# A change to a kernel

A Trainium2 kernel in raw Bass for eight cores. Each change is traced through the code before it is run; then its result is given, and at the end why.

## The inputs

From the reference program:

~~~python
D_MODEL = 1024
BATCH = 1
SEQ = 512
DEPTH = 1
N_MIXERS = 3
HEAD_DIM = 64
N_HEADS = D_MODEL // HEAD_DIM
Q_DIM = N_HEADS * HEAD_DIM
Q_BLOCK = 128
ALIBI_MAX = 8.0
NORM_EPS = 1e-6
NEG_BIG = -1e30
FORCE_SCORE = 1e4
NSA_KV_HEADS = 4
NSA_GROUP = N_HEADS // NSA_KV_HEADS
NSA_KV_DIM = NSA_KV_HEADS * HEAD_DIM
CMP_BLOCK = 32
CMP_STRIDE = 16
CMP_HIDDEN = 256
SEL_BLOCK = 64
N_SELECT = 16
NSA_WINDOW = 512
NSA_IN = Q_DIM + 6 * NSA_KV_DIM + 3 * N_HEADS
SWA_KV_HEADS = 2
SWA_GROUP = N_HEADS // SWA_KV_HEADS
SWA_KV_DIM = SWA_KV_HEADS * HEAD_DIM
SWA_WINDOW = 128
SWA_IN = Q_DIM + 2 * SWA_KV_DIM
FOX_HEADS = N_HEADS
FOX_IN = 3 * Q_DIM + FOX_HEADS
D_FF = 2816
CONV_WIDTH = 3
N_NSA_LAYERS = (DEPTH - 0 + N_MIXERS - 1) // N_MIXERS
N_SWA_LAYERS = (DEPTH - 1 + N_MIXERS - 1) // N_MIXERS
N_FOX_LAYERS = (DEPTH - 2 + N_MIXERS - 1) // N_MIXERS
kernel_name = 'hybrid_nsa_swa_fox_convglu'
_drawn_inputs = setup_inputs
def setup_inputs(seed: int = 0) -> dict:
    key = jax.random.key(seed)
    k = jax.random.split(key, 20)
    def dense(kk, shape, fan_in):
        return jax.random.normal(kk, shape, jnp.float32) * fan_in ** -0.5
    def gain(kk, shape):
        return 1.0 + 0.05 * jax.random.normal(kk, shape, jnp.float32)
    return {
        'x': jax.random.normal(k[0], (BATCH, SEQ, D_MODEL), jnp.float32),
        'attn_norm': gain(k[1], (DEPTH, D_MODEL)),
        'mlp_norm': gain(k[2], (DEPTH, D_MODEL)),
        'final_norm': gain(k[3], (D_MODEL,)),
        'nsa_w_in': dense(k[4], (N_NSA_LAYERS, D_MODEL, NSA_IN), D_MODEL),
        'nsa_cmp_pos': 0.1 * jax.random.normal(k[5], (N_NSA_LAYERS, 2, CMP_BLOCK, HEAD_DIM), jnp.float32),
        'nsa_cmp_w1': dense(k[6], (N_NSA_LAYERS, 2, CMP_BLOCK * HEAD_DIM, CMP_HIDDEN), CMP_BLOCK * HEAD_DIM),
        'nsa_cmp_w2': dense(k[7], (N_NSA_LAYERS, 2, CMP_HIDDEN, HEAD_DIM), CMP_HIDDEN),
        'nsa_w_out': dense(k[8], (N_NSA_LAYERS, Q_DIM, D_MODEL), Q_DIM),
        'swa_w_in': dense(k[9], (N_SWA_LAYERS, D_MODEL, SWA_IN), D_MODEL),
        'swa_sinks': 0.5 * jax.random.normal(k[10], (N_SWA_LAYERS, N_HEADS), jnp.float32),
        'swa_w_out': dense(k[11], (N_SWA_LAYERS, Q_DIM, D_MODEL), Q_DIM),
        'fox_w_in': dense(k[12], (N_FOX_LAYERS, D_MODEL, FOX_IN), D_MODEL),
        'fox_f_bias': jax.random.uniform(k[13], (N_FOX_LAYERS, FOX_HEADS), jnp.float32, minval=2.0, maxval=5.0),
        'fox_w_out': dense(k[14], (N_FOX_LAYERS, Q_DIM, D_MODEL), Q_DIM),
        'mlp_w_up': dense(k[15], (DEPTH, D_MODEL, 2 * D_FF), D_MODEL),
        'mlp_conv_w': dense(k[16], (DEPTH, CONV_WIDTH, 2 * D_FF), CONV_WIDTH),
        'mlp_conv_b': 0.02 * jax.random.normal(k[17], (DEPTH, 2 * D_FF), jnp.float32),
        'mlp_w_down': dense(k[18], (DEPTH, D_FF, D_MODEL), D_FF),
    }
def setup_inputs(seed=0):
    import zlib
    import numpy as np
    out = dict(_drawn_inputs(seed))
    spreads = {}
    factors = {'mlp_conv_b': 4.121}
    for name, (base, spread) in spreads.items():
        noise = np.random.default_rng([zlib.crc32(name.encode()), seed]).standard_normal(out[name].shape)
        drawn = base * np.exp(spread * noise) if base else spread * noise
        out[name] = __import__('jax').numpy.asarray(drawn.astype(out[name].dtype))
    for name, factor in factors.items():
        out[name] = (out[name] * factor).astype(out[name].dtype)
    return out
~~~

## The kernel

This version passes the check below. Parts that the changes do not touch are left out, as marked.

~~~python
from contextlib import ExitStack
import numpy as np
import concourse.bass as bass
from concourse import mybir
F32 = mybir.dt.float32
F32R = mybir.dt.float32r
ALU = mybir.AluOpType
ACT = mybir.ActivationFunctionType
AX = mybir.AxisListType.X
CORES = 8
P = 128
T = 512
D = 1024
KT = D // P
TB = T // P
HD = 64
HEADS = D // HD
GROUPS = 4
R = HEADS // GROUPS
KV = GROUPS * HD
COL_KC, COL_VC, COL_KS, COL_VS, COL_KW, COL_VW, COL_GATE = (D + n * KV for n in range(7))
GATES = 3 * HEADS
CMP, STRIDE = 32, 16
NC = T // STRIDE
TP = T + CMP // 2
CJ = CMP * HD // P
HID = 256
HH = HID // P
FF = 2816
FT = FF // P
TAPS = 3
EPS = 1e-6
SCALE = HD ** -0.5
MASKED = 1e32
GELU_C = 0.7978845608028654
OWN = T // CORES
HALO = TAPS - 1
Q = OWN + HALO
Q0 = T - Q
PAIRS = GROUPS // 2
TILES = GROUPS * R * OWN // P
UNITS = TILES + 1
HROWS = HEADS * HALO
GQ = R * Q
BRANCHES = 2
N_KCVC = 0
N_Q = N_KCVC + GROUPS
N_KS = N_Q + KT
N_KW = N_KS + PAIRS
N_V = N_KW + PAIRS
N_W1 = N_V + 4
N_OUT = N_W1 + 2 * CJ // 4
N_UP = N_OUT + KT
N_DOWN = N_UP + 2 * FT
N_END = N_DOWN + FT
SPLIT = [n for n in range(N_W1) if not N_Q <= n < N_KS]
WHOLE = [n for n in range(N_END) if n not in SPLIT]
CHUNK = 4
CHUNK_BLOCKS = [CHUNK] * (FT // CHUNK) + [FT % CHUNK]
CHUNKS = len(CHUNK_BLOCKS)
SIDES = 2
DH, DQ = D // 2, D // 4
HTOK = 32
SPAIRS = 2 * PAIRS * BRANCHES
PROBS = 2 * SPAIRS + 1
BROWS = BRANCHES * HROWS
BIASES = 4
DVE_CHUNK = 3
DVE_TILES = {0: (0, 3), 1: (3, 6), 2: (6, 8)}
WARM = 18
HALO_PLACE = SPAIRS
T_ORDER = list(range(SPAIRS)) + [PROBS - 1] + list(range(SPAIRS, PROBS - 1)) + list(range(PROBS, PROBS + 3))
COPIES_ACT, COPIES_DVE = (PROBS + 3) // 2 + 1, (PROBS + 3) // 2 + GROUPS - 1
W1_PLACES = [1, 3, 5, 8, 10, 13, 14, 15]
RING = 10
SPLIT_RING = 3
LATE_C2, LATE_PARTS, LATE_KEYS, LATE_FIRST, LATE_LAST, LATE_HALF = 4, 2 * SPLIT_RING, 4, 4, 1, 2
LATE_EARLY = LATE_C2 + LATE_PARTS + LATE_KEYS + LATE_FIRST + LATE_HALF
LATE = LATE_EARLY + LATE_LAST + LATE_HALF
def chunk_tiles(c):
    return CHUNK_BLOCKS[c] * SIDES
def up_tile(c, k):
    w = CHUNK_BLOCKS[c] * P * SIDES
    return N_UP + sum(CHUNK_BLOCKS[:c]) * SIDES + k * w // D, k * w % D
N_HALO = up_tile(DVE_CHUNK, 0)[0]
def last_up_tile(c):
    return up_tile(c, KT - 1)[0]
def convs(c):
    return SIDES * sum(CHUNK_BLOCKS[:c + 1])
V_AGAIN, V_MGAIN = 0, KT
V_POS = 2 * KT
V_TAP = V_POS + 2 * CJ
V_CB = V_TAP + TAPS * 2 * FT
V_END = V_CB + 2 * FT
C_DIST, C_DISTH = 0, T
C_BC = 2 * T
C_SLOPE = C_BC + UNITS * NC
C_VALID = C_SLOPE + UNITS
C_HALO = C_VALID + UNITS
C_HEAD = C_HALO + 1
C_END = C_HEAD + HEADS
def tile_places():
    table = [(n % RING, n - RING if n >= RING else None) for n in range(N_W1 + RING)]
    free = [(RING + s, None) for s in range(LATE_EARLY)] + [(table[n][0], n) for n in range(N_W1, N_OUT)]
    free += [(RING + s, None) for s in range(LATE_EARLY, LATE)]
    for n in range(N_END - len(table)):
        if n >= len(free):
            used = N_OUT + n - (LATE + N_OUT - N_W1)
            free.append((table[used][0], used))
        table.append(free[n])
    return table
PLACES = tile_places()
def slot_of(n):
    return PLACES[n]
def fills(n):
    s, before = slot_of(n)
    return 1 if before is None else 1 + fills(before)
def split_index(n):
    return SPLIT.index(n)
def unit_of(n):
    p, r = divmod(n, 4)
    return p // 2, p % 2, r // 2, r % 2
def build(nc):
    x_d = nc.dram_tensor("xT", [KT, P, T], F32, kind="ExternalInput").ap()
    xq_d = nc.dram_tensor("x_own", [P, DH], F32, kind="ExternalInput").ap()
    xh_d = nc.dram_tensor("x_halo", [P, DQ], F32, kind="ExternalInput").ap()
    w_d = nc.dram_tensor("weights", [N_END, P, D], F32, kind="ExternalInput").ap()
    vec_d = nc.dram_tensor("vectors", [P, V_END], F32, kind="ExternalInput").ap()
    tab_d = nc.dram_tensor("positions", [P, C_END], F32, kind="ExternalInput").ap()
    wg_d = nc.dram_tensor("w_gate", [P, KT, GATES], F32, kind="ExternalInput").ap()
    w2k_d = nc.dram_tensor("w2_k", [P, HH, P], F32, kind="ExternalInput").ap()
    w2v_d = nc.dram_tensor("w2_v", [P, HH, HD], F32, kind="ExternalInput").ap()
    fg_d = nc.dram_tensor("final_gain", [P, DH], F32, kind="ExternalInput").ap()
    out_d = nc.dram_tensor("out", [P, DH], F32, kind="ExternalOutput").ap()
    with ExitStack() as ctx:
        place = [(nc.sbuf_base + 31) // 32 * 32]
        def size(shape):
            n = 4
            for s in shape[1:]:
                n *= s
            return (n + 31) // 32 * 32
        def at(off, name, shape, dt=F32):
            assert off + size(shape) <= nc.sbuf_usable_end, (name, off)
            return nc.alloc_sbuf_tensor_at(name, shape, dt, offset=off)
        def sb(name, shape, dt=F32):
            off = place[0]
            place[0] = off + size(shape)
            return at(off, name, shape, dt)
        def sem(name):
            return ctx.enter_context(nc.semaphore(name))
# ... lines 151 to 153 left out
        x1, x1h = sb("x1", [P, DH]), sb("x1h", [P, DQ])
# ... lines 155 to 158 left out
        sumsq, meansq, rstd_tok = sb("sumsq", [P, TB + 6]), sb("meansq", [P, TB + 5]), sb("rstd_tok", [P, TB + 5])
# ... lines 160 to 176 left out
        xT = at(off, "xT_s", [P, KT, T])
# ... lines 178 to 183 left out
        result, sq1 = at(off + 3 * size([P, KT, Q]), "result", [P, DH]), at(off + 3 * size([P, KT, Q]) + DH * 4, "sq1", [P, DH])
# ... lines 185 to 191 left out
        sq = at(off, "sq", [P, KT, T])
# ... lines 193 to 200 left out
        after = [off]
        def late_sb(name, shape, dt=F32):
            after[0] += size(shape)
            assert after[0] <= off + size([P, BRANCHES, TB, GROUPS, GQ])
            return at(after[0] - size(shape), name, shape, dt)
        aT = late_sb("aT", [P, FT, OWN])
# ... lines 207 to 209 left out
        fgain = late_sb("fgain", [P, DH])
# ... lines 211 to 214 left out
        slots = [sb(f"slot{s}", [P, D]) for s in range(RING)]
# ... lines 216 to 220 left out
        bank = [ctx.enter_context(nc.psum_tensor(f"bank{n}", [P, 512], F32)) for n in range(8)]
        sc, tr = bank[4:6], bank[6:8]
# ... lines 223 to 226 left out
        own_in, fgain_in = sem("own_in"), sem("fgain_in")
        const_ready, mean_done, rstd_done = sem("const_ready"), sem("mean_done"), sem("rstd_done")
        blk_done, bias_done, p_scaled = sem("blk_done"), sem("bias_done"), sem("p_scaled")
        sq_done, sq_added = sem("sq_done"), sem("sq_added")
        conv0, u_factor_done = sem("conv0"), sem("u_factor_done")
        own_out, rows_made, rows_ready, uh_copied, uhT_done = sem("own_out"), sem("rows_made"), sem("rows_ready"), sem("uh_copied"), sem("uhT_done")
        hT_h_done, wh_done, hq_done = sem("hT_h_done"), sem("wh_done"), sem("hq_done")
        row_done, q_copied, gate_copied = sem("row_done"), sem("q_copied"), sem("gate_copied")
        q_done, gate_tanh, exp_done, gel_tanh = sem("q_done"), sem("gate_tanh"), sem("exp_done"), sem("gel_tanh")
        v_done, pt_act, g_tanh, c_exp = sem("v_done"), sem("pt_act"), sem("g_tanh"), sem("c_exp")
        c2_shifted = sem("c2_shifted")
        x1_squared, halo_mult, halo_summed = sem("x1_squared"), sem("halo_mult"), sem("halo_summed")
        uT_done, a_high, y_copied, x2_squared = sem("uT_done"), sem("a_high"), sem("y_copied"), sem("x2_squared")
        dve_low, hT_done, diag_step, diag_done = sem("dve_low"), sem("hT_done"), sem("diag_step"), sem("diag_done")
        c2_done, k_done = sem("c2_done"), sem("k_done")
        gate_step, gates_done, masked = sem("gate_step"), sem("gates_done"), sem("masked")
        gel_copied, gel_step, gel_done, cmp_done = sem("gel_copied"), sem("gel_step"), sem("gel_done"), sem("cmp_done")
        gel_turned, gelT_done = sem("gel_turned"), sem("gelT_done")
        recip_done, rs_done, pt_dve = sem("recip_done"), sem("rs_done"), sem("pt_dve")
        c_step, c_shifted, c_scaled = sem("c_step"), sem("c_shifted"), sem("c_scaled")
        oT_even, oT_odd, x1_done, hT2_done = sem("oT_even"), sem("oT_odd"), sem("x1_done"), sem("hT2_done")
        u_copied, conv1, conv_done, silu_done = sem("u_copied"), sem("conv1"), sem("conv_done"), sem("silu_done")
        act_done, aT_done, y_added, x2_done, out_done = (
            sem("act_done"), sem("aT_done"), sem("y_added"), sem("x2_done"), sem("out_done"))
        ms_ready, row_ready, v_ready = sem("ms_ready"), sem("row_ready"), sem("v_ready")
        split_used, whole = sem("split_tiles_used"), sem("whole_tiles_used")
        gate_ready, gates_ready, qT_ready = sem("gate_ready"), sem("gates_ready"), sem("qT_ready")
        scores_ready, cmp_ready, tr_ready, o_ready = sem("scores_ready"), sem("cmp_ready"), sem("tr_ready"), sem("o_ready")
        comp_ready = sem("comp_ready")
        hT2_ready, uT_ready = sem("hT2_ready"), sem("uT_ready")
        block = ctx.enter_context(nc.Block())
        def wait_tile(eng, n):
            eng.wait_ge(slot_in[slot_of(n)[0]], 16 * fills(n))
        def wait_low(eng, i):
            eng.wait_ge(dve_low, i + 1)
        def wait_used(eng, n):
            if n in SPLIT:
                eng.wait_ge(split_used, split_index(n) + 1)
            else:
                eng.wait_ge(whole, WHOLE.index(n) + 1)
        def rows(unit):
            return slice(0, HROWS) if unit == TILES else slice(0, P)
        def halo_cols(g):
            return slice(g * R * HALO, (g + 1) * R * HALO)
        def half(g):
            return slice(HD * (g % 2), HD * (g % 2) + HD)
        def channel(c, side, b):
            return side * FT + CHUNK * c + b
        def slope(unit, r):
            return tab[r, C_SLOPE + unit:C_SLOPE + unit + 1]
        def score_rows(n):
            return slice(0, BROWS) if n == PROBS - 1 else slice(0, P)
        def bank_t(n):
            return (sc[0], sc[1], tr[0], tr[1])[n % 4]
        def score_bank(n):
            return (tr[0], tr[1], sc[0], sc[1])[n % 4]
        def pt_unit(eng, copy, place_, done):
# ... lines 284 to 288 left out
            elif n == PROBS - 1:
                src = src[:, 0:TB * BROWS].rearrange("p (k b g c) -> p b k g c", k=TB, b=BRANCHES, g=GROUPS)
                for b in range(BRANCHES):
                    copy(pt[:, b, :, :, R * OWN:GQ], src[:, b]).then_inc(done, 1)
            elif n < PROBS + 2:
                i = n - PROBS
                copy(pc_T[:, i * P:i * P + P], src[:, 0:P]).then_inc(done, 1)
            else:
                for g in range(GROUPS):
                    r = slice(NC * g, NC * g + NC)
                    copy(pc_T[r, R * OWN:GQ], src[r, halo_cols(g)]).then_inc(done, 1)
        def o_copy(g, copy, done):
            js, src = slice(R * (g // 2), R * (g // 2) + R), bank[g // 2][half(g), :]
            copy(oT[half(g), js, HALO:Q], src[:, 0:R * OWN].rearrange("p (j t) -> p j t", t=OWN)).then_inc(done, 1)
            copy(oT[half(g), js, 0:HALO], src[:, R * OWN:GQ].rearrange("p (j t) -> p j t", t=HALO)).then_inc(done, 1)
        @block.sync
        def _(sp):
            def x_block(k):
                sp.dma_start(xT[:, k, :], x_d[k]).then_inc(x_in[k], 16)
            sp.dma_start(slots[0][:, 0:DH], w_d[0, :, 0:DH]).then_inc(first_in, 16)
            x_block(0)
            sp.dma_start(slots[0][:, DH:D], w_d[0, :, DH:D]).then_inc(slot_in[0], 16)
            x_block(1)
            for n in range(1, N_END):
                s, before = slot_of(n)
                if 2 <= n <= KT // 2:
                    sp.wait_ge(x_in[2 * n - 3], 16)
                if before in SPLIT:
                    wait_low(sp, split_index(before))
                elif before is not None:
                    wait_used(sp, before)
                    if N_HALO <= before < N_HALO + KT:
                        sp.wait_ge(halo_mult, HALO * (before - N_HALO + 1))
                elif s == RING:
                    sp.wait_ge(blk_done, 4 * GROUPS)
                elif s == RING + LATE_C2:
                    wait_used(sp, N_V + 3)
                elif s == RING + LATE_C2 + LATE_PARTS:
                    sp.wait_ge(masked, PROBS)
                elif s == RING + LATE_C2 + LATE_PARTS + LATE_KEYS:
                    sp.wait_ge(tr_ready, SPAIRS)
                elif s == RING + LATE_EARLY - LATE_HALF:
                    wait_used(sp, N_W1 + 3)
                elif s == RING + LATE_EARLY:
                    sp.wait_ge(tr_ready, PROBS)
                elif s == RING + LATE_EARLY + LATE_LAST:
                    wait_used(sp, N_OUT - 1)
                sp.dma_start(slots[s][:, :], w_d[n]).then_inc(slot_in[s], 16)
                if n < KT // 2:
                    x_block(2 * n)
                    x_block(2 * n + 1)
                if n == N_V:
                    sp.dma_start(x1[:, :], xq_d).then_inc(own_in, 16)
                    sp.dma_start(x1h[:, :], xh_d).then_inc(own_in, 16)
                if n == N_DOWN:
                    sp.wait_ge(o_ready, PAIRS)
                    sp.dma_start(fgain[:, :], fg_d).then_inc(fgain_in, 16)
            sp.wait_ge(out_done, 1)
            sp.dma_start(out_d, result[:, :]).then_inc(stored, 16)
            sp.wait_ge(stored, 16)
        @block.gpsimd
        def _(pool):
# ... lines 351 to 373 left out
            def root(n, cols_):
                pool.wait_ge(mean_done, n + 1)
                g_.tensor_tensor(rstd_tok[:, cols_], meansq[:, cols_], half_pow[:, cols_], ALU.pow).then_inc(rstd_done, 1)
            def bias_unit(i):
                if i >= BIASES:
                    pool.wait_ge(masked, 4 * ((i - BIASES) // 2 + 1))
                if i < TILES:
                    h, pr, e = i // 4, i // 2 % 2, i % 2
                    unit, r, c = 4 * h + 2 * e + pr, slice(0, P), C_DIST
                else:
                    unit, r, c = TILES, slice(0, BROWS), C_DISTH
                g_.tensor_scalar(bias[r, i % BIASES, :], tab[r, c:c + T], slope(unit, r), 1.0, ALU.mult, ALU.mult).then_inc(bias_done, 1)
# ... lines 386 to 398 left out
            def scale(n):
                r = score_rows(n)
                g_.tensor_scalar(prob[r, n, :], prob[r, n, :], rs[r, n:n + 1], 1.0, ALU.mult, ALU.mult).then_inc(p_scaled, 1)
            def conv_begin(c):
                pool.wait_ge(uT_done, c + 1)
                if c >= 2:
                    pool.wait_ge(act_done, c - 1)
                for side in range(SIDES):
                    for b in range(CHUNK_BLOCKS[c]):
                        m = channel(c, side, b)
                        g_.tensor_scalar(conv[:, c % 2, side, b, :], uT[:, c % 2, side, b, HALO:Q], vec[:, V_TAP + 2 * 2 * FT + m:V_TAP + 2 * 2 * FT + m + 1],
                                         vec[:, V_CB + m:V_CB + m + 1], ALU.mult, ALU.add).then_inc(conv0, 1)
            pool.wait_ge(hT_done, KT)
            pool.wait_ge(dve_low, 2)
            g_.tensor_tensor(hq[:, :, :], xT[:, :, T - P:T], vec[:, V_AGAIN:V_AGAIN + KT].unsqueeze(2).broadcast_to([P, KT, P]), ALU.mult).then_inc(hq_done, 1)
            root(0, slice(0, TB + 2))
            pool.wait_ge(tab_in, 16)
# ... lines 416 to 426 left out
            pool.wait_ge(rstd_done, 2)
            g_.tensor_copy(u_factor[:, 0:1], rstd_tok[:, TB + 2:TB + 3]).then_inc(u_factor_done, 1)
            g_.tensor_tensor(u_factor[:, 1:2], rstd_tok[:, TB + 3:TB + 4], tab[:, C_HALO:C_HALO + 1], ALU.mult).then_inc(u_factor_done, 1)
            for c in range(CHUNKS):
                conv_begin(c)
            root(2, slice(TB + 4, TB + 5))
        @block.scalar
        def _(act):
# ... lines 435 to 437 left out
            a.activation(table_first[:, :], ones[:, 0:1], ACT.Copy)
            def high(i):
                n = SPLIT[i]
                wait_tile(act, n)
                if i >= SPLIT_RING:
                    act.wait_ge(split_used, i - SPLIT_RING + 1)
                a.activation(wh[:, i % SPLIT_RING, :], slots[slot_of(n)[0]][:, :], ACT.Copy).then_inc(wh_done, 1)
            def highs(first, end):
                for i in range(first, end):
                    high(i)
            def copy(dst, src):
                return a.activation(dst, src, ACT.Copy)
            def exp(n):
                r = score_rows(n)
                act.wait_ge(masked, n + 1)
                a.activation(prob[r, n, :], prob[r, n, :], ACT.Exp, scale=-1.0, bias=mn[r, n:n + 1], accum_out=sums[r, n:n + 1]).then_inc(exp_done, 1)
            def exps(first, end):
                for n in range(first, end):
                    exp(n)
            i_ks, i_kw, i_v = (split_index(n) for n in (N_KS, N_KW, N_V))
            act.wait_ge(first_in, 16)
            a.activation(wh[:, 0, 0:DH], slots[0][:, 0:DH], ACT.Copy).then_inc(first_high, 1)
            act.wait_ge(vec_in, 16)
            for k in range(KT):
                act.wait_ge(x_in[k], 16)
                a.activation(hT_h[:, k, :], xT[:, k, :], ACT.Identity, scale=vec[:, V_AGAIN + k:V_AGAIN + k + 1]).then_inc(hT_h_done, 1)
                if k == 0:
                    wait_tile(act, 0)
                    a.activation(wh[:, 0, DH:D], slots[0][:, DH:D], ACT.Copy).then_inc(wh_done, 1)
                if k in (1, 3):
                    high(k // 2 + 1)
            high(3)
            a.dma_start(wg[:, :, :], wg_d).then_inc(wg_in, 16)
            a.dma_start(tab[:, :], tab_d).then_inc(tab_in, 16)
            a.dma_start(w2k[:, :, :], w2k_d).then_inc(w2_in, 16)
            a.dma_start(w2v[:, :, :], w2v_d).then_inc(w2_in, 16)
            for k in range(KT):
                a.activation(sq[:, k, :], xT[:, k, :], ACT.Square).then_inc(sq_done, 1)
            high(i_ks)
            act.wait_ge(row_ready, 1)
            copy(rstd[:, :], sc[1][:, :]).then_inc(row_done, 1)
            highs(i_ks + 1, i_ks + 2)
            high(i_kw)
            act.wait_ge(rstd_done, 1)
            wait_used(act, N_KS - 1)
            a.activation(q_tok[:, :], tr[0][:, :], ACT.Identity, scale=rstd_tok[:, TB:TB + 1]).then_inc(q_copied, 1)
            a.activation(qh_tok[:, :], tr[1][:, 0:DQ], ACT.Identity, scale=rstd_tok[:, TB + 1:TB + 2]).then_inc(q_copied, 1)
            act.wait_ge(gate_ready, 1)
            a.activation(gate_tok[:, :], sc[0][:, GATES:2 * GATES], ACT.Identity, scale=rstd_tok[:, TB - 1:TB]).then_inc(gate_copied, 1)
            act.wait_ge(c2_done, 2 * GROUPS)
            for c in range(2):
                copy(c2[c][HD:P, :, 0:T - 1], c2[c][0:HD, :, 1:T]).then_inc(c2_shifted, 1)
            high(i_kw + 1)
            act.wait_ge(const_ready, 17)
            act.wait_ge(qT_ready, 2)
            a.activation(qT[:, :, :].rearrange("p (e k) t -> p k e t", e=2), tr[0][:, :].rearrange("p (k e t) -> p k e t", e=2, t=OWN),
                         ACT.Copy, scale=-SCALE).then_inc(q_done, 1)
# ... lines 495 to 509 left out
            def gelu_tanh(c):
                act.wait_ge(gel_step, 3 * c + 3)
                a.activation(gel2[:, c, :], gel2[:, c, :], ACT.Tanh, scale=GELU_C).then_inc(gel_tanh, 1)
            high(i_v + 3)
            def v_tokens(t):
                if t < TB - 1:
                    act.wait_ge(v_ready, t + 1)
                else:
                    wait_used(act, N_V + 3)
                a.activation(v[:, t, :], bank[t][:, :], ACT.Identity, scale=rstd_tok[:, t:t + 1]).then_inc(v_done, 1)
            exps(0, 12)
            v_tokens(0)
# ... lines 522 to 541 left out
            act.wait_ge(x1_done, 1)
            a.activation(sq1[:, :], x1[:, :], ACT.Square, accum_out=sumsq[:, TB + 2:TB + 3]).then_inc(x1_squared, 1)
            act.wait_ge(x1_done, 2)
            a.activation(sq1h[:, :], x1h[:, :], ACT.Square, accum_out=sumsq[:, TB + 3:TB + 4]).then_inc(x1_squared, 1)
            def u_copy(c):
                w = CHUNK_BLOCKS[c] * P
                wait_used(act, last_up_tile(c))
                if c == 0:
                    act.wait_ge(u_factor_done, 2)
                if c >= 2:
                    act.wait_ge(uT_ready, c - 1)
                a.activation(u_tok[:, c % 2, 0:w], bank[c % 2][:, 0:w], ACT.Identity, scale=u_factor[:, 0:1]).then_inc(u_copied, 1)
                if c == DVE_CHUNK:
                    act.wait_ge(halo_summed, 1)
                a.activation(uh_tok[:, c % 2, 0:w // 2], bank[2 + c % 2][:, 0:w // 2], ACT.Identity, scale=u_factor[:, 1:2]).then_inc(uh_copied, 1)
            def gate_silu(c):
                act.wait_ge(conv_done, convs(c))
                n = CHUNK_BLOCKS[c]
                a.activation(th[:, c % 2, 0:n, :], conv[:, c % 2, 1, 0:n, :], ACT.Tanh, scale=0.5).then_inc(g_tanh, 1)
            def channels_first(c):
                n = CHUNK_BLOCKS[c]
                act.wait_ge(uT_ready, c + 1)
                if c >= 2:
                    act.wait_ge(conv_done, convs(c - 2))
                copy(uT[:, c % 2, :, 0:n, HALO:Q], tr[0][:, 0:n * P].rearrange("p (b s t) -> p s b t", b=n, s=SIDES)).then_inc(uT_done, 1)
# ... lines 567 to 578 left out
        def _(dve):
            v_ = nc.vector
            def gain(col):
                return vec[:, col:col + 1]
            def lows(*which):
                for i in which:
                    r = i % SPLIT_RING
                    dve.wait_ge(wh_done, i + 1)
                    v_.tensor_tensor(wl[:, r, :], slots[slot_of(SPLIT[i])[0]][:, :], wh[:, r, :].bitcast(F32), ALU.subtract).then_inc(dve_low, 1)
# ... lines 588 to 628 left out
            def keys(b, h):
                wait_used(dve, (N_KS, N_KW)[b] + h)
                v_.tensor_tensor(kT[b][:, h, :], bank[2 * b + h][:, :], rstd[:, :], ALU.mult).then_inc(k_done, 1)
# ... lines 632 to 650 left out
            def masks(first, end):
                for n in range(first, end):
                    r, i = score_rows(n), 2 * (n // 4) + n % 2
                    dve.wait_ge(scores_ready, n // 2 + 1)
                    dve.wait_ge(bias_done, i + 1)
                    v_.tensor_tensor_reduce(prob[r, n, :], score_bank(n)[r, :], bias[r, i % BIASES, :], 1.0, 10 * MASKED, ALU.add, ALU.min,
                                            mn[r, n:n + 1]).then_inc(masked, 1)
# ... lines 658 to 671 left out
            def gelu_begin(c):
                x_, y_ = gel_tok[:, c, :], gel2[:, c, :]
                wait_used(dve, N_W1 + 4 * c + 3)
                v_.tensor_copy(x_, bank[2 * c][:, 0:HID]).then_inc(gel_copied, 1)
                dve.wait_ge(gel_copied, c + 1)
                v_.tensor_tensor(y_, x_, x_, ALU.mult).then_inc(gel_step, 1)
                dve.wait_ge(gel_step, 3 * c + 1)
                v_.tensor_scalar(y_, y_, 0.044715, 1.0, ALU.mult, ALU.add).then_inc(gel_step, 1)
                dve.wait_ge(gel_step, 3 * c + 2)
                v_.tensor_tensor(y_, y_, x_, ALU.mult).then_inc(gel_step, 1)
            def gelu_end(c):
                x_, y_ = gel_tok[:, c, :], gel2[:, c, :]
                dve.wait_ge(gel_tanh, c + 1)
                v_.tensor_scalar(y_, y_, 0.5, 0.5, ALU.mult, ALU.add).then_inc(gel_done, 1)
                dve.wait_ge(gel_done, 2 * c + 1)
                v_.tensor_tensor(x_, y_, x_, ALU.mult).then_inc(gel_done, 1)
            def gel_channels(c):
                dve.wait_ge(gel_turned, c + 1)
                v_.tensor_copy(gel[:, c, :, :], bank[2 * c + 1][:, 0:HID].rearrange("p (h n) -> p h n", h=HH)).then_inc(gelT_done, 1)
# ... lines 691 to 707 left out
            def c_wait(n):
                dve.wait_ge(c_step, n)
            def by_group(z):
                return z.rearrange("p (h e r) n -> p h e r n", h=PAIRS, e=2)
            def by_heads(z):
                return z.rearrange("p (r h e) n -> p h e r n", h=PAIRS, e=2)
            dve.wait_ge(comp_ready, 1)
            bc = tab[:, C_BC:C_BC + TILES * NC].rearrange("p (u n) -> p u n", n=NC)
            for e in range(2):
                v_.tensor_tensor(by_heads(pc[:, 0:TILES, :])[:, :, e], bank[e][:, 0:TILES * NC // 2].rearrange("p (h r n) -> p h r n", h=PAIRS, n=NC),
                                 by_group(bc)[:, :, e], ALU.add).then_inc(c_step, 1)
            v_.tensor_tensor(pc[0:HROWS, TILES, :], bank[0][0:HROWS, TILES * NC:UNITS * NC], tab[0:HROWS, C_BC + TILES * NC:C_BC + UNITS * NC],
                             ALU.add).then_inc(c_step, 1)
            c_wait(3)
            v_.tensor_reduce(mn_c[:, :], pc[:, :, :], AX, ALU.min).then_inc(c_step, 1)
# ... lines 723 to 725 left out
            dve.wait_ge(c_exp, 1)
            v_.tensor_reduce(sums_c[:, :], pc[:, :, :], AX, ALU.add).then_inc(c_step, 1)
            c_wait(5)
            v_.reciprocal(rs_c[:, :], sums_c[:, :]).then_inc(c_step, 1)
# ... lines 730 to 750 left out
            dve.wait_ge(own_out, 1)
            v_.tensor_tensor(x1[:, :], sc[0][:, :], x1[:, :], ALU.add).then_inc(x1_done, 1)
            dve.wait_ge(hT2_ready, 1)
            mgain = vec[:, V_MGAIN:V_MGAIN + KT]
            v_.tensor_tensor(hT2[:, :, :].rearrange("p (h k) t -> p h k t", h=2), tr[0][:, :].rearrange("p (k h t) -> p h k t", h=2, t=OWN),
                             mgain.rearrange("p (h k) -> p h k", h=2).unsqueeze(3).broadcast_to([P, 2, KT // 2, OWN]), ALU.mult).then_inc(hT2_done, 1)
            wait_used(dve, N_UP - 1)
            v_.tensor_tensor(x1h[:, :], sc[1][:, 0:DQ], x1h[:, :], ALU.add).then_inc(x1_done, 1)
            dve.wait_ge(hT2_ready, 2)
            v_.tensor_tensor(hT2h[:, :, :].rearrange("p (q k) t -> p q k t", q=4), tr[1][:, 0:DQ].rearrange("p (k q t) -> p q k t", q=4, t=HTOK),
                             mgain.rearrange("p (q k) -> p q k", q=4).unsqueeze(3).broadcast_to([P, 4, KT // 4, HTOK]), ALU.mult).then_inc(hT2_done, 1)
            dve.wait_ge(rows_ready, 1)
            v_.tensor_scalar(meansq[:, TB + 2:TB + 4], sc[1][:, DQ:DQ + 2], 1.0 / D, EPS, ALU.mult, ALU.add).then_inc(mean_done, 1)
            def conv_halo(c):
                n = CHUNK_BLOCKS[c]
                dve.wait_ge(uT_ready, c + 1)
                src = tr[1][:, 0:n // 2 * P].rearrange("p (b s h t) -> p s h b t", b=n // 2, s=SIDES, h=2)
                if c:
                    dve.wait_ge(conv_done, convs(c - 1))
                for side in range(SIDES):
                    v_.tensor_copy(uT[:, c % 2, side, 0:n, 0:HALO].rearrange("p (h b) t -> p h b t", h=2), src[:, side, :, :, 0:HALO]).then_inc(uhT_done, 1)
            def conv_end(c):
                for tap, done in ((1, conv1), (0, conv_done)):
                    for side in range(SIDES):
                        for b in range(CHUNK_BLOCKS[c]):
                            m = channel(c, side, b)
                            dve.wait_ge(conv0 if tap else conv1, convs(c - 1) + side * CHUNK_BLOCKS[c] + b + 1)
                            if tap == 1 and side == 0 and b == 0:
                                dve.wait_ge(uhT_done, 2 * c + 2)
                            v_.scalar_tensor_tensor(conv[:, c % 2, side, b, :], uT[:, c % 2, side, b, tap:tap + OWN], gain(V_TAP + tap * 2 * FT + m),
                                                    conv[:, c % 2, side, b, :], ALU.mult, ALU.add).then_inc(done, 1)
            def silu(c):
                s, n = c % 2, CHUNK_BLOCKS[c]
                dve.wait_ge(g_tanh, c + 1)
                v_.scalar_tensor_tensor(th[:, s, 0:n, :], th[:, s, 0:n, :], 1.0, conv[:, s, 1, 0:n, :], ALU.add, ALU.mult).then_inc(silu_done, 1)
                dve.wait_ge(silu_done, c + 1)
                v_.scalar_tensor_tensor(aT[:, CHUNK * c:CHUNK * c + n, :], th[:, s, 0:n, :], 0.5, conv[:, s, 0, 0:n, :], ALU.mult, ALU.mult).then_inc(act_done, 1)
            def halo_tiles(first, end):
                for k in range(first, end):
                    tile = slots[slot_of(N_HALO + k)[0]]
                    wait_tile(dve, N_HALO + k)
                    for t in range(HALO):
                        if k == 0:
                            v_.tensor_scalar(acc[:, t, :], tile[:, :], hT2h[:, k, t:t + 1], 1.0, ALU.mult, ALU.mult).then_inc(halo_mult, 1)
                        else:
                            dve.wait_ge(halo_mult, HALO * (k - 1) + t + 1)
                            v_.scalar_tensor_tensor(acc[:, t, :], tile[:, :], hT2h[:, k, t:t + 1], acc[:, t, :], ALU.mult, ALU.add).then_inc(halo_mult, 1)
            dve.wait_ge(hT2_done, 2)
            for c in range(CHUNKS + 1):
                if c:
                    silu(c - 1)
                if c in DVE_TILES:
                    halo_tiles(*DVE_TILES[c])
                if c < CHUNKS:
                    conv_halo(c)
                    conv_end(c)
            wait_used(dve, N_END - 1)
            for z in range(2):
                v_.tensor_tensor(x1[:, DQ * z:DQ * z + DQ], sc[0][:, DQ * z:DQ * z + DQ], x1[:, DQ * z:DQ * z + DQ], ALU.add).then_inc(x2_done, 1)
            dve.wait_ge(rows_ready, 2)
            v_.tensor_scalar(meansq[:, TB + 4:TB + 5], sc[1][:, DQ + 2:DQ + 3], 1.0 / D, EPS, ALU.mult, ALU.add).then_inc(mean_done, 1)
            dve.wait_ge(x2_done, 2)
            dve.wait_ge(fgain_in, 16)
            dve.wait_ge(rstd_done, 3)
            v_.scalar_tensor_tensor(result[:, :], x1[:, :], rstd_tok[:, TB + 4:TB + 5], fgain[:, :], ALU.mult, ALU.mult).then_inc(out_done, 1)
        @block.tensor
        def _(pe):
            t_ = nc.tensor
            def parts(n):
                wait_low(pe, split_index(n))
                return split_index(n) % SPLIT_RING
            def project(n, dst):
                s = parts(n)
                for k in range(KT):
                    c = slice(k * P, (k + 1) * P)
                    t_.matmul(dst[:, :], wh[:, s, c], hT_h[:, k, :], start=(k == 0), stop=False)
                    t_.matmul(dst[:, :], wl[:, s, c], hT_h[:, k, :], start=False, stop=False)
                    m = t_.matmul(dst[:, :], wh[:, s, c], hT_l[:, k, :], start=False, stop=(k == KT - 1))
                m.then_inc(split_used, 1)
            def project_blocks(i):
                s = N_KCVC + i
                for kk in range(2):
                    k = 2 * i + kk
# ... lines 834 to 844 left out
            def own_tokens(n, dst, h, first, last):
                wait_tile(pe, n)
                for z in range(2):
                    m = t_.matmul(dst[OWN * z:OWN * z + OWN, :], h[:, HALO:Q], slots[slot_of(n)[0]][:, DH * z:DH * z + DH], start=first, stop=last)
                return m
            def halo_tokens(n, dst, h, first, last):
                for q in range(4):
                    m = t_.matmul(dst[HTOK * q:HTOK * q + HTOK, 0:DQ], h[:, 0:HTOK], slots[slot_of(n)[0]][:, DQ * q:DQ * q + DQ], start=first, stop=last)
                m.then_inc(whole, 1)
            pe.wait_ge(const_ready, 1)
            for _ in range(WARM):
# ... lines 856 to 872 left out
            pe.wait_ge(diag_done, 1)
            t_.matmul(sc[1][:, :], ones[:, :], diag, start=True, stop=True).then_inc(row_ready, 1)
            pe.wait_ge(wg_in, 16)
            for k in range(KT):
# ... lines 877 to 887 left out
            pe.wait_ge(gate_copied, 1)
            t_.matmul(sc[1][:, 64:64 + GATES], to_rows[:, :, :].rearrange("p e t -> p (e t)"), gate_tok[:, :], start=True, stop=True).then_inc(gates_ready, 1)
            t_.matmul(sc[1][0:BROWS, P:P + GATES], to_halo[:, :, :].rearrange("p h t -> p (h t)"), gate_tok[:, :], start=True, stop=True)\
                .then_inc(gates_ready, 1)
# ... lines 892 to 910 left out
            def halo_scores():
                pe.wait_ge(masked, PROBS - 4)
                for h in range(PAIRS):
                    for b in range(BRANCHES):
                        m = t_.matmul(tr[0][HROWS * b:HROWS * b + HROWS, :], q_halo[:, h, :], kT[b][:, h, :], start=(h == 0), stop=(h == PAIRS - 1))
                m.then_inc(scores_ready, 1)
# ... lines 917 to 936 left out
            def turn_gel(c):
                pe.wait_ge(gel_done, 2 * c + 2)
                for h in range(HH):
                    m = t_.transpose(bank[2 * c + 1][:, h * P:(h + 1) * P], gel_tok[:, c, h * P:(h + 1) * P], ident[:, :])
                m.then_inc(gel_turned, 1)
            def compressed_keys():
                pe.wait_ge(w2_in, 32)
                pe.wait_ge(gelT_done, 1)
                for h in range(HH):
                    m = t_.matmul(bank[1][:, 0:P], w2k[:, h, :], gel[:, 0, h, :], start=(h == 0), stop=(h == HH - 1))
                m.then_inc(cmp_ready, 1)
            def compressed_values():
                pe.wait_ge(gelT_done, 2)
                for h in range(HH):
                    for g in range(GROUPS):
                        m = t_.matmul(bank[2][g * NC:(g + 1) * NC, 0:HD], gel[:, 1, h, g * NC:(g + 1) * NC], w2v[:, h, :], start=(h == 0), stop=(h == HH - 1))
                m.then_inc(cmp_ready, 1)
            def compressed_scores():
                pe.wait_ge(cmp_done, 2)
                pe.wait_ge(gate_tanh, 3)
                for u in range(TILES):
                    g, pr = divmod(u, 2)
                    j = R * (g // 2) + 2 * pr
                    c = (u // 4 * 2 + pr) * NC
                    t_.matmul(bank[g % 2][:, c:c + NC], qT[half(g), j:j + 2, :].rearrange("p j t -> p (j t)"), kc_g[half(g), g // 2, :], start=True, stop=True)
                for h in range(PAIRS):
                    m = t_.matmul(bank[0][0:HROWS, TILES * NC:UNITS * NC], q_halo[:, h, :], kc_g[:, h, :], start=(h == 0), stop=(h == PAIRS - 1))
                m.then_inc(comp_ready, 1)
            def with_w1(c, m_):
                if c == 0 and m_ % 2:
                    transposes(m_ // 2)
                elif c == 1 and m_ in W1_PLACES:
                    transposes(SPAIRS + W1_PLACES.index(m_))
                elif c == 1 and m_ == 6:
                    turn_gel(0)
                elif c == 1 and m_ == 9:
                    compressed_keys()
                elif c == 1 and m_ == 11:
                    compressed_scores()
# ... lines 976 to 1008 left out
            def weighted(h, b):
                for k in range(TB):
                    for g in (2 * h, 2 * h + 1):
                        t_.matmul(bank[h][half(g), 0:GQ], v[:, k, b * KV + g * HD:b * KV + g * HD + HD], pt[:, b, k, g, :],
                                  start=(b == 0 and k == 0), stop=False)
            def weighted_compressed(h):
                for g in (2 * h, 2 * h + 1):
                    r = slice(NC * g, NC * g + NC)
                    m = t_.matmul(bank[h][half(g), 0:GQ], vc[r, :], pc_T[r, :], start=False, stop=True)
                m.then_inc(o_ready, 1)
# ... lines 1019 to 1043 left out
            for j in range(KT):
                halo_tokens(N_OUT + j, sc[1], oT[:, j, :], j == 0, j == KT - 1)
                if j == R - 1:
                    pe.wait_ge(x1_done, 1)
                    for k in range(4):
                        m = t_.transpose(tr[0][:, k * P:(k + 1) * P], x1[:, k * P:(k + 1) * P], ident[:, :])
                    m.then_inc(hT2_ready, 1)
            def halo_channels():
                pe.wait_ge(x1_done, 2)
                for k in range(2):
                    m = t_.transpose(tr[1][:, k * P:(k + 1) * P], x1h[:, k * P:(k + 1) * P], ident[:, :])
                m.then_inc(hT2_ready, 1)
            def channels(c):
                pe.wait_ge(u_copied, c + 1)
# ... lines 1058 to 1065 left out
                for b in range(CHUNK_BLOCKS[c] // 2):
                    m = t_.transpose(tr[1][:, b * P:(b + 1) * P], uh_tok[:, c % 2, b * P:(b + 1) * P], ident[:, :])
                m.then_inc(uT_ready, 1)
            def sum_halo():
                pe.wait_ge(halo_mult, HALO * KT)
                for t in range(HALO):
                    for q in range(4):
                        m = t_.matmul(bank[2 + DVE_CHUNK % 2][HTOK * q:HTOK * q + HTOK, 0:DQ], pick[:, t, :], acc[:, t, DQ * q:DQ * q + DQ],
                                      start=(t == 0), stop=(t == HALO - 1))
                m.then_inc(halo_summed, 1)
            for c in range(CHUNKS):
# ... lines 1077 to 1082 left out
                def side(k, z):
                    n, col = up_tile(c, k)
                    return slots[slot_of(n)[0]][:, col + w * z:col + w * z + w]
                for k in range(KT):
# ... lines 1087 to 1089 left out
                    if c == DVE_CHUNK:
                        m.then_inc(whole, 1)
                    if k == 3 and c == 0:
                        halo_channels()
# ... lines 1094 to 1097 left out
                    if k == 5 and c == 0:
                        pe.wait_ge(rows_made, 6)
                        pe.wait_ge(x1_squared, 2)
                        t_.matmul(sc[1][:, DQ:DQ + 1], halves[:, :], sumsq[:, TB + 2:TB + 3], start=True, stop=True)
                        t_.matmul(sc[1][:, DQ + 1:DQ + 2], quarters[:, :], sumsq[:, TB + 3:TB + 4], start=True, stop=True).then_inc(rows_ready, 1)
                if c == 0:
                    pe.wait_ge(hT2_done, 2)
                for k in range(KT if c != DVE_CHUNK else 0):
                    for q in range(4):
                        n, col = up_tile(c, k)
                        m = t_.matmul(bank[2 + c % 2][HTOK * q:HTOK * q + HTOK, 0:w // 2], hT2h[:, k, :],
                                      slots[slot_of(n)[0]][:, col + w // 2 * q:col + w // 2 * (q + 1)], start=(k == 0), stop=(k == KT - 1))
                    if k == KT - 1 or up_tile(c, k)[0] != up_tile(c, k + 1)[0]:
                        m.then_inc(whole, 1)
            for f in range(FT):
                if f == 2:
                    channels(CHUNKS - 1)
                wait_tile(pe, N_DOWN + f)
                if f % CHUNK == 0:
                    pe.wait_ge(act_done, f // CHUNK + 1)
                for h in range(2):
                    m = t_.matmul(sc[0][OWN * h:OWN * h + OWN, :], aT[:, f, :], slots[slot_of(N_DOWN + f)[0]][:, 512 * h:512 * h + 512],
                                  start=(f == 0), stop=(f == FT - 1))
                m.then_inc(whole, 1)
            for z in range(2):
                pe.wait_ge(x2_squared, z + 1)
                m = t_.matmul(sc[1][:, DQ + 2:DQ + 3], halves[:, :], sumsq[:, TB + 4 + z:TB + 5 + z], start=(z == 0), stop=(z == 1))
            m.then_inc(rows_ready, 1)
def head_order():
    return [2 * R * (j // R) + j % R + R * e for j in range(KT) for e in range(2)]
def positions(core):
    first = T - OWN * (core + 1)
    w = np.arange(T)
    start = STRIDE * np.arange(NC)
    tab = np.zeros((P, C_END), np.float32)
    slopes = 2.0 ** (-8.0 * np.arange(1, HEADS + 1) / HEADS)
    row = np.arange(P)
    units = [(row, T - OWN + row % OWN, lambda u: 2 * u + row // OWN)] * TILES
    hrow = np.arange(HROWS)
    units.append((hrow, Q0 + hrow % HALO, lambda u: hrow // HALO))
    for u, (r, tok, head) in enumerate(units):
        dist = tok[:, None] - w[None, :]
# ... lines 1140 to 1157 left out
    def cols(w, *starts):
        return np.concatenate([w[:, :, c:c + HD] for c in starts], axis=2).transpose(1, 0, 2)
    def pair(w, c):
        return cols(w, c, c + HD)
# ... lines 1162 to 1181 left out
    def by_partition(a):
        a = np.asarray(a)
        return a.reshape(-1, P).T
# ... lines 1185 to 1208 left out
~~~

## The check

Each version is built for the chip and then run in the instruction-level simulator with its race detector on. The run must end, and the outputs must be finite and agree with the reference within bounds. A version can fail by a data race, a semaphore race, a deadlock, NaN or inf, wrong values, a read of memory that it has not written, or a refusal by the build. The simulator fills memory that was never written with NaN and refuses most reads of bytes that still belong to an earlier tile.

## Change 1, to the kernel above

~~~diff
--- before.py
+++ after.py
@@ -74,6 +74,7 @@
 W1_PLACES = [1, 3, 5, 8, 10, 13, 14, 15]
 RING = 10
 SPLIT_RING = 3
+LAST_DOWN = 3
 LATE_C2, LATE_PARTS, LATE_KEYS, LATE_FIRST, LATE_LAST, LATE_HALF = 4, 2 * SPLIT_RING, 4, 4, 1, 2
 LATE_EARLY = LATE_C2 + LATE_PARTS + LATE_KEYS + LATE_FIRST + LATE_HALF
 LATE = LATE_EARLY + LATE_LAST + LATE_HALF
@@ -248,12 +249,13 @@
         u_copied, conv1, conv_done, silu_done = sem("u_copied"), sem("conv1"), sem("conv_done"), sem("silu_done")
         act_done, aT_done, y_added, x2_done, out_done = (
             sem("act_done"), sem("aT_done"), sem("y_added"), sem("x2_done"), sem("out_done"))
+        gained = sem("gained")
         ms_ready, row_ready, v_ready = sem("ms_ready"), sem("row_ready"), sem("v_ready")
         split_used, whole = sem("split_tiles_used"), sem("whole_tiles_used")
         gate_ready, gates_ready, qT_ready = sem("gate_ready"), sem("gates_ready"), sem("qT_ready")
         scores_ready, cmp_ready, tr_ready, o_ready = sem("scores_ready"), sem("cmp_ready"), sem("tr_ready"), sem("o_ready")
         comp_ready = sem("comp_ready")
-        hT2_ready, uT_ready = sem("hT2_ready"), sem("uT_ready")
+        hT2_ready, uT_ready, down_done = sem("hT2_ready"), sem("uT_ready"), sem("down_done")
         block = ctx.enter_context(nc.Block())
         def wait_tile(eng, n):
             eng.wait_ge(slot_in[slot_of(n)[0]], 16 * fills(n))
@@ -468,12 +470,12 @@
                     high(k // 2 + 1)
             high(3)
             a.dma_start(wg[:, :, :], wg_d).then_inc(wg_in, 16)
+            for k in range(KT):
+                a.activation(sq[:, k, :], xT[:, k, :], ACT.Square).then_inc(sq_done, 1)
+            high(i_ks)
             a.dma_start(tab[:, :], tab_d).then_inc(tab_in, 16)
             a.dma_start(w2k[:, :, :], w2k_d).then_inc(w2_in, 16)
             a.dma_start(w2v[:, :, :], w2v_d).then_inc(w2_in, 16)
-            for k in range(KT):
-                a.activation(sq[:, k, :], xT[:, k, :], ACT.Square).then_inc(sq_done, 1)
-            high(i_ks)
             act.wait_ge(row_ready, 1)
             copy(rstd[:, :], sc[1][:, :]).then_inc(row_done, 1)
             highs(i_ks + 1, i_ks + 2)
@@ -804,15 +806,21 @@
                 if c < CHUNKS:
                     conv_halo(c)
                     conv_end(c)
-            wait_used(dve, N_END - 1)
+            wait_used(dve, N_END - LAST_DOWN - 1)
+            v_.tensor_tensor(x1[:, :], sc[0][:, :], x1[:, :], ALU.add).then_inc(y_added, 1)
+            dve.wait_ge(y_added, 1)
             for z in range(2):
-                v_.tensor_tensor(x1[:, DQ * z:DQ * z + DQ], sc[0][:, DQ * z:DQ * z + DQ], x1[:, DQ * z:DQ * z + DQ], ALU.add).then_inc(x2_done, 1)
+                dve.wait_ge(down_done, z + 1)
+                v_.tensor_tensor(x1[:, DQ * z:DQ * z + DQ], bank[2 * z][:, 0:DQ], x1[:, DQ * z:DQ * z + DQ], ALU.add).then_inc(x2_done, 1)
+            dve.wait_ge(fgain_in, 16)
+            for z in range(2):
+                dve.wait_ge(x2_done, z + 1)
+                v_.tensor_tensor(result[:, DQ * z:DQ * z + DQ], x1[:, DQ * z:DQ * z + DQ], fgain[:, DQ * z:DQ * z + DQ], ALU.mult).then_inc(gained, 1)
             dve.wait_ge(rows_ready, 2)
             v_.tensor_scalar(meansq[:, TB + 4:TB + 5], sc[1][:, DQ + 2:DQ + 3], 1.0 / D, EPS, ALU.mult, ALU.add).then_inc(mean_done, 1)
-            dve.wait_ge(x2_done, 2)
-            dve.wait_ge(fgain_in, 16)
+            dve.wait_ge(gained, 2)
             dve.wait_ge(rstd_done, 3)
-            v_.scalar_tensor_tensor(result[:, :], x1[:, :], rstd_tok[:, TB + 4:TB + 5], fgain[:, :], ALU.mult, ALU.mult).then_inc(out_done, 1)
+            v_.tensor_scalar(result[:, :], result[:, :], rstd_tok[:, TB + 4:TB + 5], 1.0, ALU.mult, ALU.mult).then_inc(out_done, 1)
         @block.tensor
         def _(pe):
             t_ = nc.tensor
@@ -1115,10 +1123,17 @@
                 wait_tile(pe, N_DOWN + f)
                 if f % CHUNK == 0:
                     pe.wait_ge(act_done, f // CHUNK + 1)
-                for h in range(2):
-                    m = t_.matmul(sc[0][OWN * h:OWN * h + OWN, :], aT[:, f, :], slots[slot_of(N_DOWN + f)[0]][:, 512 * h:512 * h + 512],
-                                  start=(f == 0), stop=(f == FT - 1))
-                m.then_inc(whole, 1)
+                if f < FT - LAST_DOWN:
+                    for h in range(2):
+                        m = t_.matmul(sc[0][OWN * h:OWN * h + OWN, :], aT[:, f, :], slots[slot_of(N_DOWN + f)[0]][:, DH * h:DH * h + DH],
+                                      start=(f == 0), stop=(f == FT - LAST_DOWN - 1))
+                    m.then_inc(whole, 1)
+            for z in range(2):
+                for f in range(FT - LAST_DOWN, FT):
+                    for h in range(2):
+                        m = t_.matmul(bank[2 * z][OWN * h:OWN * h + OWN, 0:DQ], aT[:, f, :],
+                                      slots[slot_of(N_DOWN + f)[0]][:, DH * h + DQ * z:DH * h + DQ * z + DQ], start=(f == FT - LAST_DOWN), stop=(f == FT - 1))
+                m.then_inc(down_done, 1)
             for z in range(2):
                 pe.wait_ge(x2_squared, z + 1)
                 m = t_.matmul(sc[1][:, DQ + 2:DQ + 3], halves[:, :], sumsq[:, TB + 4 + z:TB + 5 + z], start=(z == 0), stop=(z == 1))
~~~

### Trace

1. Hunks, in order.
   - `LAST_DOWN = 3` is a new constant.
   - Semaphores `gained` and `down_done` are new. `y_added`, already declared, gets an increment and a wait.
   - ACT: the DMAs of `tab`, `w2k` and `w2v` move behind the eight squares and `high(i_ks)`.
   - DVE tail: the add of `sc[0]` (bank 4) to `x1` now waits for tile `N_END - 4`. Halves from `bank[0]` and `bank[2]` follow, then `result = x1 * fgain` by halves, then an in-place scale of `result`.
   - PE: down tiles 19 to 21 leave `sc[0]` and the `whole` count. They run by column half into `bank[2 * z]`, with `down_done`.

2. Tile numbers. CJ = 32·64/128 = 16, so N_Q = 4, N_KS = 12, N_KW = 14, N_V = 16, N_W1 = 20, N_OUT = 28, N_UP = 36, N_DOWN = 80 and N_END = 102. `SPLIT` holds 0 to 3 and 12 to 19, twelve tiles. `WHOLE` therefore holds 90.

3. Does anything wait for a `whole` count that is no longer reached? Three increments go, so the final count is 87. The DVE waits for tile 98: `WHOLE.index(98) + 1` = 87, made by f = 18, the last trip inside `if f < FT - LAST_DOWN`. On SP, `before` matters. LATE_EARLY = 4+6+4+4+2 = 20 and LATE = 23; the first 30 places are the ring, `free` starts with 20+8+3 = 31 entries, and its last index is 71, giving used = 28+71-31 = 68. No SP wait names a tile above 68, so the missing increments starve none of the printed waiters.

4. Do tiles 99 to 101 and the last `aT` blocks have their waits? The first loop still runs f = 0 to 21, with `wait_tile(pe, N_DOWN + f)` before the `if`. At f = 20, `f % CHUNK == 0` gives `act_done` 6. Chunks have 4,4,4,4,4,2 blocks, so count 6 covers f = 20 and 21, and f = 19 was covered by count 5 at f = 16. All waits precede the z loop on the same in-order queue. The slots are not refilled afterwards by step 3.

5. Are banks 0 and 2 free? Chunks write `bank[c % 2]` and `bank[2 + c % 2]`. Chunk 4 uses banks 0 and 2; chunk 5 uses 1 and 3, and `sum_halo` uses bank 3. The ACT reads of chunk 4 are in `u_copy(4)`. At f = 2 the PE runs `channels(5)`, whose printed line is `pe.wait_ge(u_copied, c + 1)`, so 6. The sixth increment is by `u_copy(5)`, queued on ACT after both reads of `u_copy(4)`; the Trainium skill (PSUM) says that ScalarE's queue is strict FIFO. The z loop follows f = 21, well after that wait. The chunk-4 transposes of `uh_tok` also needed that copy. Both banks are free.

6. Accumulation. z = 0: f = 19 with start on rows 0:64 and 64:128 of bank 0, f = 20 plain, f = 21 stop. z = 1 does the same in bank 2. Could the second start erase the first row half? The Trainium skill (PSUM) puts the clear at bank times 32-partition quadrant, and the halves lie in quadrants 0-1 and 2-3. In `sc[0]`, start is f = 0 and stop is f = 18, which only shifts the end. Each matmul writes 256 fp32 columns of one bank, which is legal.

7. Column mapping. `sc[0]` row half h, column c, holds output column 512h + c. The new slice is `DH * h + DQ * z` to +256, put at columns 0:256 of bank 2z and added to `x1[:, DQ * z:DQ * z + DQ]`. For h = 1, z = 1 that is weight columns 768 to 1023 added to x1 columns 256 to 511. Nothing is counted twice: f = 0 to 18 plus 19 to 21 is 22.

8. Ordering on the DVE. The whole-width add increments `y_added`, and `dve.wait_ge(y_added, 1)` follows. No other printed line touches `y_added`; an increment in a left-out line is not seen. Half 0 waits for `down_done` 1, reads bank 0 while the PE writes bank 2; half 1 waits for 2. The increment sits on the last matmul of the half, and matmuls complete in program order. PSUM is only one input of each add. The `sc[0]` read overlaps PE writes to banks 0 and 2 only, so no bank is shared.

9. Is `x1` still free for the first add? The earlier square of `x1` feeds `x1_squared`, which the PE awaited before `rows_ready` 1, awaited by the DVE. The transposes precede `hT2_ready` 1. The final ACT squares lie in left-out lines; `x2_done` still gives 1 and 2 in the same half order, after final values. The DVE's `gained` products only read `x1`, and reads of this SBUF tensor beside reads do no harm.

10. `result` is now written before `rows_ready` 2. What can lie beneath it? It starts at `off + 3 * size([P, KT, Q])`, and `sq1` starts 2048 bytes later, exactly where the 512 fp32 of `result` end. The final squares' destination is not printed. At `down_done` 1 every chunk, `act_done` 6 and all up matmuls are past, so earlier users of an overlaid region have finished. `fgain` is awaited by `fgain_in` 16 before its read. The in-place scale waits for `gained` 2 and `rstd_done` 3, and the store waits for `out_done` 1. Row factors and gains commute, so the values agree up to rounding.

11. Can the tail deadlock? The `x2_done` increments precede every new DVE wait on `fgain_in` and `gained`. ACT squares lead to `x2_squared`, then PE `rows_ready` 2, DVE `mean_done` 3, the pool's `root(2)` and `rstd_done` 3. The DVE needs nothing from that chain before it increments `mean_done`. SP issues `fgain` after `o_ready`, long satisfied. The chain is acyclic.

12. Moved DMAs: can `high(i_ks)` now need `tab` or `w2`? i = 4 waits for tile 12, in slot 2 refilled after `dve_low` 3, and for `split_used` 2. These rest on `wh_done` and the split matmuls. The pool's printed wait on `tab_in` comes after `root(0)`, and its earlier `hT_done`, `dve_low` and `mean_done` come from the DVE. Some early DVE lines are left out; none printed uses `tab` before this. `w2_in` is awaited at its full 32 in `compressed_keys`, far later. ACT's own `const_ready` 17 wait stands after the issues.

13. Forecast. The riskiest new accesses are the PE writes to banks 0 and 2 after chunk 4; `pe.wait_ge(u_copied, c + 1)` at f = 2 closes them. The early write to `result` rests partly on an unprinted destination, but the adjacent `sq1` makes a clash unlikely. The counts, columns and waits traced all hold, so a pass is expected.

Verdict before the run: it passes the check (chance of passing: 88 in 100).

### Result

The version passed the check. It also gave the right result on a Trainium2 chip.

## Why change 1 passed

A near version failed with a data race:

~~~text
PsumBankConflict: PSUM bank conflict (core 0): DVE READ(bank4) and the earlier PE WRITE(bank4) both use PSUM bank 4, partitions 0-31, and nothing orders them: the earlier instruction is PE instruction #962 and engine DVE is only synchronized with PE instructions through #961.
Prior Instruction I-2486 :  PE Matmult out=[dt.float32@bank4_set+256:[[512, 64], [1, 256]]] in=[dt.float32@slot13_134_set+256:[[1024, 128], [1, 256]], dt.float32@aT_111_set+1216:[[1408, 128], [1, 64]]] start_tensor_calc=False stop_tensor_calc=False tile_size=(128, 64) tile_position=(0, 0) 
[cut]
~~~

From that version to this one:

~~~diff
--- before.py
+++ after.py
@@ -807,7 +807,10 @@
                     conv_halo(c)
                     conv_end(c)
+            wait_used(dve, N_END - LAST_DOWN - 1)
+            v_.tensor_tensor(x1[:, :], sc[0][:, :], x1[:, :], ALU.add).then_inc(y_added, 1)
+            dve.wait_ge(y_added, 1)
             for z in range(2):
                 dve.wait_ge(down_done, z + 1)
-                v_.tensor_tensor(x1[:, DQ * z:DQ * z + DQ], sc[0][:, DQ * z:DQ * z + DQ], x1[:, DQ * z:DQ * z + DQ], ALU.add).then_inc(x2_done, 1)
+                v_.tensor_tensor(x1[:, DQ * z:DQ * z + DQ], bank[2 * z][:, 0:DQ], x1[:, DQ * z:DQ * z + DQ], ALU.add).then_inc(x2_done, 1)
             dve.wait_ge(fgain_in, 16)
             for z in range(2):
@@ -1124,11 +1127,11 @@
                     for h in range(2):
                         m = t_.matmul(sc[0][OWN * h:OWN * h + OWN, :], aT[:, f, :], slots[slot_of(N_DOWN + f)[0]][:, DH * h:DH * h + DH],
-                                      start=(f == 0), stop=False)
+                                      start=(f == 0), stop=(f == FT - LAST_DOWN - 1))
                     m.then_inc(whole, 1)
             for z in range(2):
                 for f in range(FT - LAST_DOWN, FT):
                     for h in range(2):
-                        m = t_.matmul(sc[0][OWN * h:OWN * h + OWN, DQ * z:DQ * z + DQ], aT[:, f, :],
-                                      slots[slot_of(N_DOWN + f)[0]][:, DH * h + DQ * z:DH * h + DQ * z + DQ], start=False, stop=(f == FT - 1 and z == 1))
+                        m = t_.matmul(bank[2 * z][OWN * h:OWN * h + OWN, 0:DQ], aT[:, f, :],
+                                      slots[slot_of(N_DOWN + f)[0]][:, DH * h + DQ * z:DH * h + DQ * z + DQ], start=(f == FT - LAST_DOWN), stop=(f == FT - 1))
                 m.then_inc(down_done, 1)
             for z in range(2):
~~~

The change could most easily have broken at the overlap it creates: the DVE adds the first column half of the down product while the PE still computes the second. It holds because the halves lie in different PSUM banks. The PE writes `bank[2 * z]`, so bank 0 and then bank 2, and the DVE reads bank 0 after `down_done` 1. `sc[0]`, bank 4, is read once behind `wait_used(dve, N_END - LAST_DOWN - 1)`, after its last matmul (f = 18).

The near version kept both halves in `sc[0]`. Its message names a PE matmul at bank 4 column 256, `slot13` column 256 and `aT` element 1216 = 19 · 64. That is f = 19, h = 0, z = 1, the first matmul after the one carrying `down_done` 1, which fits "#962" against "through #961". The DVE read is likely the z = 0 add, on columns 0 to 255. Disjoint columns do not help: the message, and the Trainium skill on PSUM, forbid two engines in one bank and quadrant at once. The rule comes from both.

The original kernel read the down product in `sc[0]` only after `wait_used(dve, N_END - 1)`. Banks 0 and 2 are reusable because chunk 4's ACT reads precede `u_copy(5)`, and `channels(CHUNKS - 1)` waits for `u_copied` 6.

The trace in hindsight. The forecast was right. Step 8 decided it, with step 5 for the reuse of banks 0 and 2. One false step, 11: "The DVE needs nothing from that chain before it increments `mean_done`". The DVE first runs `dve.wait_ge(rows_ready, 2)`, which is in that chain; the chain is still acyclic, because the `x2_done` adds come before that wait. The counts recompute: 102 tiles, 90 whole, 87 at tile 98, last reused tile 68. Steps 9, 10 and 12 rested partly on left-out lines: the final squares and their destination, and the early DVE work. The pass settles those for the simulator, and the correct chip result agrees.

To carry over. When a change lets one engine read part of a matmul result while the PE computes the rest, check that the two parts lie in different PSUM banks (or quadrants), since disjoint columns of one bank still conflict.
